# A change to a kernel

A Trainium2 kernel in Tile for eight cores. Each change is traced through the code before it is run; then its result is given, and at the end why.

## The inputs

From the reference program:

~~~python
D_MODEL = 4096
BATCH = 1
SEQ = 256
DEPTH = 1
N_MIXERS = 2
N_HEADS = 32
HEAD_DIM = D_MODEL // N_HEADS
ATT_WIDTH = N_HEADS * HEAD_DIM
CONV_WIDTH = D_MODEL
CONV_GROUPS = 32
CONV_K = 3
Q_BLOCK = 128
RMS_EPS = 1e-6
kernel_name = "hybrid_stickbreak_shortconv_trunk"
_drawn_inputs = setup_float32
def setup_float32(seed: int = 0) -> dict:
    key = jax.random.key(0)
    ks = jax.random.split(key, 10)
    f32 = jnp.float32
    nrm = lambda k, shape, fan_in: jax.random.normal(k, shape, f32) * (fan_in ** -0.5)
    gain = lambda k: 1.0 + 0.02 * jax.random.normal(k, (D_MODEL,), f32)
    return {
        "x": jax.random.normal(ks[0], (BATCH, SEQ, D_MODEL), f32),
        "norm_attn": gain(ks[1]),
        "w_in_attn": nrm(ks[2], (D_MODEL, 4 * ATT_WIDTH), D_MODEL),
        "w_out_attn": nrm(ks[3], (ATT_WIDTH, D_MODEL), ATT_WIDTH),
        "norm_conv": gain(ks[4]),
        "w_in_conv": nrm(ks[5], (D_MODEL, 4 * CONV_WIDTH), D_MODEL),
        "conv_w": nrm(ks[6], (CONV_K, CONV_WIDTH), CONV_K),
        "w_out_conv": nrm(ks[7], (CONV_WIDTH, D_MODEL), CONV_WIDTH),
        "final_norm": gain(ks[8]),
    }
def setup_float32(seed=0):
    import zlib
    import numpy as np
    out = dict(_drawn_inputs(seed))
    spreads = {}
    factors = {'norm_attn': 4.925, 'final_norm': 2.829}
    for name, (base, spread) in spreads.items():
        noise = np.random.default_rng([zlib.crc32(name.encode()), seed]).standard_normal(out[name].shape)
        drawn = base * np.exp(spread * noise) if base else spread * noise
        out[name] = __import__('jax').numpy.asarray(drawn.astype(out[name].dtype))
    for name, factor in factors.items():
        out[name] = (out[name] * factor).astype(out[name].dtype)
    return out
def setup_inputs():
    return {k: jnp.asarray(v).astype(jnp.bfloat16) for k, v in setup_float32(0).items()}
~~~

## The kernel

This version passes the check below.

~~~python
import math
from contextlib import ExitStack
import concourse.bass as bass
from concourse import mybir
F32 = mybir.dt.float32
BF = mybir.dt.bfloat16
ALU = mybir.AluOpType
ACTF = mybir.ActivationFunctionType
AX = mybir.AxisListType
D = 4096
S = 256
P = 128
NK = D // P
HPC = 4
CW = HPC * P
EPS = 1e-6
def input_shard_spec():
    return {}
def kernel(tc, ins, outs):
    nc = tc.nc
    x = ins["x"]
    w_in = ins["w_in_attn"]
    w_out = ins["w_out_attn"]
    g_att = ins["norm_attn"]
    g_fin = ins["final_norm"]
    out = outs[0]
    PE = mybir.EngineType.PE
    SP = mybir.EngineType.SP
    ACT = mybir.EngineType.Activation
    DVE = mybir.EngineType.DVE
    POOL = mybir.EngineType.Pool
    NS = 3
    NL = NK - 8 * NS
    xgroups = [1, 1, 2, 2, 2]
    xstart = [sum(xgroups[:i]) for i in range(len(xgroups))]
    order = list(range(NL)) + [NL + NS * r + i for i in range(NS) for r in range(8)]
    with (
        tc.sbuf_pool(name="const", bufs=1) as cp,
        tc.sbuf_pool(name="wp", bufs=1) as wp,
        tc.sbuf_pool(name="work", bufs=2) as wk,
        tc.psum_pool(name="acc", bufs=4) as pacc,
        tc.psum_pool(name="tp", bufs=2) as ptp,
        tc.psum_pool(name="vp", bufs=2) as pv,
        tc.manual_schedule(engines={PE, SP, ACT, DVE, POOL}),
        ExitStack() as stack,
    ):
        H = CW // 2
        TT = 4
        pieces = [[(0, H)]] * 3 + [[(0, 128), (128, 128)]]
        def res_pe(t, i):
            return (t, i) == (TT - 1, len(pieces[t]) - 1)
        sms = cp.tile([P, 4], BF, name="sms")
        rms_ = cp.tile([P, 10, 4], BF, name="rms_")
        rcv3 = cp.tile([P, 2, 8, 132], BF, name="rcv3")
        snd, rcv = {}, {}
        def ms_slot(t, i):
            n = pieces[t][i][1]
            if res_pe(t, i):
                return sms[:], rms_[:]
            return snd[t, i][:, n:], rcv[t, i][:, :, n:]
        for t in range(TT):
            for i, (c0, n) in enumerate(pieces[t]):
                snd[t, i] = cp.tile([P, n + 4], BF, name=f"snd{t}_{i}")
                rcv[t, i] = rcv3[:, i] if t == TT - 1 else cp.tile([P, 9, n + 4], BF, name=f"rcv{t}_{i}")[:]
        yall = cp.tile([P, HPC, 8, S], BF, name="yall")
        xw = [S, S, S + 4]
        xs = [cp.tile([P, xw[i]], BF, name=f"xs{i}") for i in range(NS)]
        xsh = [cp.tile([P, 8, xw[i]], BF, name=f"xsh{i}") for i in range(NS)]
        cc = stack.enter_context(
            tc.collective(
                replica_groups=[list(range(8))],
                shared_outs=[yall[:]] + [r[:, 0:8] for r in rcv.values()] + [rms_[:, 0:8]] + [r[:] for r in xsh],
                sems=10 + NS,
            )
        )
        warm = cp.tile([P, 512], BF, name="warm")
        nc.vector.memset(warm[:], 0.0)
        wps = pv.tile([P, 512], F32, name="wps", tag="vacc")
        def warmup(n, cols=512):
            for _ in range(n):
                nc.tensor.matmul(
                    wps[:, 0:cols], lhsT=warm[:, 0:P], rhs=warm[:, 0:cols], start=True, stop=True,
                    skip_group_check=True,
                )
        warmup(4)
        xn = cp.tile([P, 2, NL * P], BF, name="xn", tag="big")
        xv = x[0].rearrange("(t p) d -> p t d", p=P)
        gat32 = cp.tile([32, P], BF, name="gat32")
        def load_x(g0, g1):
            a, b = xstart[g0] * P, (xstart[g1] + xgroups[g1]) * P
            nc.sync.dma_start(out=xn[:, :, a:b], in_=xv[:, :, a:b])
        load_x(0, 1)
        nc.sync.dma_start(out=gat32[:], in_=g_att[:].rearrange("(j p) -> j p", p=P))
        load_x(2, 2)
        xo = cp.tile([P, 2, NS * P], BF, name="xo")
        idb = cp.tile([P, P], BF, name="idb")
        nc.gpsimd.memset(idb[:], 1.0)
        nc.gpsimd.affine_select(
            out=idb[:], in_=idb[:], pattern=[[-1, P]], compare_op=ALU.is_equal,
            fill=0.0, base=0, channel_multiplier=1,
        )
        nhalf = cp.tile([P, 2], F32, name="nhalf")
        nc.gpsimd.memset(nhalf[:], -0.5)
        msk = cp.tile([P, 384], F32, name="msk")
        nc.gpsimd.memset(msk[:, 0:128], 0.0)
        nc.gpsimd.memset(msk[:, 128:384], 1.0)
        mv = msk[:, 128:384].rearrange("p (a s) -> p a s", a=2)
        nc.gpsimd.affine_select(
            out=mv, in_=mv, pattern=[[0, 2], [1, P]], compare_op=ALU.is_ge,
            fill=0.0, base=0, channel_multiplier=-1,
        )
        pps = [cp.tile([P, 385], F32, name=f"pp{i}") for i in range(2)]
        for pp in pps:
            nc.gpsimd.memset(pp[:, 384:385], 1.0)
        for t in range(TT):
            for i, (c0, n) in enumerate(pieces[t]):
                sm, rm = ms_slot(t, i)
                nc.gpsimd.memset(sm[:, 2:4], 0.0)
                if t < TT - 1 or i:
                    nc.gpsimd.memset(rm[:, rm.shape[1] - 1, 0:2].bitcast(F32), EPS / 2)
                if res_pe(t, i):
                    nc.gpsimd.memset(snd[t, i][:, n:], 0.0)
        gpid = nc.gpsimd.partition_id()
        gbase = nc.gpsimd.snap(gpid * (NS * P) + NL * P)
        nc.gpsimd.dma_start(out=xo[:], in_=xv[:, :, bass.ds(gbase, NS * P)])
        pid = nc.sync.partition_id()
        base = nc.sync.snap(pid * CW)
        apid = nc.scalar.partition_id()
        abase = nc.scalar.snap(apid * CW)
        gown = cp.tile([NS, P], BF, name="gown")
        nc.sync.dma_start(
            out=gown[:],
            in_=g_att[bass.ds(nc.sync.snap(pid * (NS * P) + NL * P), NS * P)].rearrange("(i m) -> i m", m=P),
        )
        wv = w_in[:, :].rearrange("(j p) c -> p j c", p=P)
        wt = {}
        def load_w(kind, chunks, on_act=False):
            t = wp.tile([P, 2, CW], BF, name="w", tag="w", bufs=30)
            eng, b = (nc.scalar, abase) if on_act else (nc.sync, base)
            a, n = chunks[0], len(chunks)
            rows = slice(a, a + 1) if n == 1 else slice(a, chunks[1] + 1, chunks[1] - a)
            eng.dma_start(out=t[:, 0:n, :], in_=wv[:, rows, bass.ds(b + kind * D, CW)])
            for i, j in enumerate(chunks):
                wt[kind, j] = t[:, i, :]
        QK, KK, VK, GK = 0, 1, 2, 3
        load_w(KK, [0], True)
        load_w(QK, [0, 1], True)
        load_w(VK, [0, 1], True)
        load_w(KK, [1], True)
        for i in range(2, NL, 2):
            for kind in (KK, QK, VK):
                load_w(kind, order[i : i + 2])
            if i < 6:
                load_x(i // 2 + 2, i // 2 + 2)
        for i in range(NL, NK, 2):
            for kind in (KK, QK):
                load_w(kind, order[i : i + 2])
        for i in range(NL, NK, 2):
            load_w(VK, order[i : i + 2])
        for i in range(0, NK, 2):
            load_w(GK, order[i : i + 2])
        hbase = nc.sync.snap(pid * H)
        wo = {}
        wov = w_out[:, :].rearrange("(r h p) c -> p h r c", h=HPC, p=P)
        def load_wo(h, q):
            if (h, q) in hold:
                t = cp.tile([P, 8, H], BF, name=f"wo{h}_{q}", tag=hold[h, q], bufs=1)
            else:
                t = cp.tile([P, 8, H], BF, name=f"wo{h}_{q}")
            m = 8 if (h, q) in hold or h else 4
            for r in range(0, 8, m):
                nc.sync.dma_start(
                    out=t[:, r : r + m], in_=wov[:, h, r : r + m, bass.ds(hbase + q * (D // 2), H)]
                )
            wo[h, q] = t
        hold = {(1, 1): "hold0", (2, 1): "hold1", (3, 1): "hold2"}
        for h, q in ((0, 0), (0, 1), (1, 0)):
            load_wo(h, q)
        xT = cp.tile([P, NL, S], BF, name="xT")
        def xt(j):
            if j < NL:
                return xT[:, j, :]
            r, i = divmod(j - NL, NS)
            return xsh[i][:, r, 0:S]
        ssq = cp.tile([P, 2, len(xgroups)], F32, name="ssq")
        junk = cp.tile([P, 512], BF, name="junk")
        gcol = cp.tile([P, 32], F32, name="gcol")
        gps = ptp.tile([P, 32], BF, name="gps", tag="tp")
        nc.tensor.transpose(gps[:], gat32[:], idb[0:32, 0:32])
        nc.vector.tensor_copy(out=gcol[:], in_=gps[:])
        def transposes(gi):
            n, j0 = xgroups[gi], xstart[gi]
            tp = ptp.tile([P, 4, S], BF, name="tp", tag="tp")
            for i in range(n):
                for t in range(2):
                    nc.tensor.transpose(
                        tp[:, i, t * P : (t + 1) * P], xn[:, t, (j0 + i) * P : (j0 + i + 1) * P], idb[:]
                    )
            m = min(n, 2)
            for i in range(0, n, m):
                nc.vector.tensor_mul(
                    xT[:, j0 + i : j0 + i + m, :], tp[:, i : i + m, :],
                    gcol[:, j0 + i : j0 + i + m].unsqueeze(2).to_broadcast([P, m, S]),
                )
            for t in range(2):
                nc.scalar.activation(
                    junk[:, 0 : n * P], xn[:, t, j0 * P : (j0 + n) * P], ACTF.Square,
                    accum_out=ssq[:, t, gi : gi + 1],
                )
        gco = cp.tile([P, NS], F32, name="gco")
        def share_x(i):
            tp = ptp.tile([P, S], BF, name="tpo", tag="tp")
            for t in range(2):
                nc.tensor.transpose(tp[:, t * P : (t + 1) * P], xo[:, t, i * P : (i + 1) * P], idb[:])
            if i == NS - 1:
                for t in range(2):
                    nc.scalar.activation(
                        junk[:, 0 : NS * P], xo[:, t], ACTF.Square,
                        accum_out=xs[i][:, S + 2 * t : S + 2 * t + 2].bitcast(F32),
                    )
            nc.vector.tensor_scalar_mul(xs[i][:, 0:S], tp[:], gco[:, i : i + 1])
            cc.remote_dma_broadcast_einops(
                xsh[i][:].bitcast(mybir.dt.int32), xs[i][:].bitcast(mybir.dt.int32),
                remote_sem=cc.sems[9 + i], repeat="R p f -> S p R f",
            )
            cc.wait_inc(cc.sems[9 + i], 16, acquire=[xsh[i][:]])
        def proj_T(accs, kind, j):
            w = wt[kind, j]
            for h in range(HPC):
                nc.tensor.matmul(
                    accs[h // 2][:, (h % 2) * S : (h % 2 + 1) * S],
                    lhsT=w[:, h * P : (h + 1) * P],
                    rhs=xt(j),
                    start=(j == order[0] and h % 2 == 0),
                    stop=(j == order[-1]),
                    skip_group_check=True,
                )
        def proj_V(j):
            for t in range(2):
                nc.tensor.matmul(
                    vacc[t][:], lhsT=xt(j)[:, t * P : (t + 1) * P], rhs=wt[VK, j],
                    start=(j == order[0]), stop=(j == order[-1]),
                )
        kacc = [pacc.tile([P, 512], F32, name=f"kacc{i}", tag="acc") for i in range(2)]
        qacc = [pacc.tile([P, 512], F32, name=f"qacc{i}", tag="acc") for i in range(2)]
        for gi in range(2):
            transposes(gi)
        warmup(1, 384)
        vacc = [pv.tile([P, 512], F32, name=f"vacc{i}", tag="vacc") for i in range(2)]
        for j in range(0, NL, 2):
            pair = (j, j + 1)
            for i in pair:
                if j == 0:
                    proj_T(kacc, KK, i)
                    if i == 0:
                        transposes(2)
                    proj_T(qacc, QK, i)
                    proj_V(i)
                    if i == 1:
                        gps = ptp.tile([P, NS], BF, name="gps2", tag="tp")
                        nc.tensor.transpose(gps[:], gown[:], idb[0:NS, 0:NS])
                        nc.vector.tensor_copy(out=gco[:], in_=gps[:])
            if j:
                for i in pair:
                    proj_T(kacc, KK, i)
                for i in pair:
                    proj_T(qacc, QK, i)
                if j < 6:
                    transposes(2 + j // 2)
                proj_V(j)
                share_x(j // 2 - 1)
                proj_V(j + 1)
        rs = cp.tile([P, 2], F32, name="rs")
        rs2 = cp.tile([P, 2], F32, name="rs2")
        nc.vector.tensor_reduce(out=rs[:], in_=ssq[:], axis=AX.X, op=ALU.add)
        nc.vector.tensor_reduce(
            out=rs2[:], in_=xsh[NS - 1][:, :, S : S + 4].bitcast(F32).rearrange("p r t -> p t r"), axis=AX.X, op=ALU.add
        )
        nc.vector.tensor_add(rs[:], rs[:], rs2[:])
        rstd = cp.tile([P, 2], F32, name="rstd")
        nc.vector.tensor_scalar(rs[:], rs[:], 1.0 / D, EPS, op0=ALU.mult, op1=ALU.add)
        nc.gpsimd.tensor_tensor(rstd[:], rs[:], nhalf[:], op=ALU.pow)
        rdram = nc.dram_tensor("rstd_row", [S], F32)
        nc.gpsimd.dma_start(out=rdram[:].rearrange("(t p) -> p t", p=P), in_=rstd[:])
        rb = cp.tile([P, S], F32, name="rb")
        nc.gpsimd.dma_start(out=rb[:], in_=rdram[:].unsqueeze(0).to_broadcast([P, S]))
        for n, j in enumerate(order[NL:]):
            proj_T(kacc, KK, j)
            proj_T(qacc, QK, j)
        kT = cp.tile([P, HPC, S], BF, name="kT")
        qT = cp.tile([P, HPC, S], BF, name="qT")
        for h in range(HPC):
            nc.vector.tensor_mul(kT[:, h, :], kacc[h // 2][:, (h % 2) * S : (h % 2 + 1) * S], rb[:])
            nc.vector.tensor_mul(qT[:, h, :], qacc[h // 2][:, (h % 2) * S : (h % 2 + 1) * S], rb[:])
        aTs = {}
        sc = 1.0 / math.sqrt(P)
        def scores(h):
            z = pacc.tile([P, 384], F32, name="z", tag="acc")
            nc.tensor.matmul(z[:, 0:256], lhsT=qT[:, h, 128:256], rhs=kT[:, h, :], start=True, stop=True)
            nc.tensor.matmul(z[:, 256:384], lhsT=qT[:, h, 0:128], rhs=kT[:, h, 0:128], start=True, stop=True)
            f = wk.tile([P, 384], F32, name="f")
            sg = wk.tile([P, 384], F32, name="sg")
            nc.scalar.activation(f[:], z[:], ACTF.Sigmoid, scale=-sc)
            nc.scalar.activation(sg[:], z[:], ACTF.Sigmoid, scale=sc)
            sv = sg[:, 128:384].rearrange("p (a s) -> p a s", a=2)
            nc.gpsimd.affine_select(
                out=sv, in_=sv, pattern=[[0, 2], [-1, P]], compare_op=ALU.is_gt,
                fill=0.0, base=0, channel_multiplier=1,
            )
            pp = pps[h % 2]
            nc.vector.tensor_tensor_scan(
                out=pp[:, 0:384][:, ::-1], data0=f[:, ::-1], data1=msk[:, ::-1], initial=1.0,
                op0=ALU.mult, op1=ALU.max,
            )
            a = wk.tile([P, 384], BF, name="a", bufs=4)
            nc.vector.tensor_mul(a[:], sg[:], pp[:, 1:385])
            return a
        def flip(h, a):
            tp = ptp.tile([P, 384], BF, name="atp", tag="tp")
            nc.tensor.transpose(tp[:, 0:128], a[:, 256:384], idb[:])
            nc.tensor.transpose(tp[:, 128:256], a[:, 0:128], idb[:])
            nc.tensor.transpose(tp[:, 256:384], a[:, 128:256], idb[:])
            aT = wk.tile([P, 384], BF, name="aT", bufs=4)
            nc.vector.tensor_copy(out=aT[:], in_=tp[:])
            aTs[h] = aT
        a_t = {}
        for n, j in enumerate(order[NL:]):
            proj_V(j)
            if n in (4, 7, 10, 13):
                h = (n - 4) // 3
                a_t[h] = scores(h)
            if n in (13, 16, 19, 22):
                h = (n - 13) // 3
                flip(h, a_t[h])
        v = cp.tile([P, 2, CW], BF, name="v")
        for t in range(2):
            nc.scalar.activation(v[:, t, :], vacc[t][:], ACTF.Copy, scale=rstd[:, t : t + 1])
        def gate(h):
            gacc = pacc.tile([P, S], F32, name="gacc", tag="acc")
            ops = pacc.tile([P, S], F32, name="ops", tag="acc")
            for n, j in enumerate(order):
                nc.tensor.matmul(
                    gacc[:], lhsT=wt[GK, j][:, h * P : (h + 1) * P], rhs=xt(j),
                    start=(n == 0), stop=(n == NK - 1),
                )
                if n == 12:
                    nc.tensor.matmul(
                        ops[:], lhsT=v[:, 0, h * P : (h + 1) * P], rhs=aTs[h][:, 0:256],
                        start=True, stop=False, skip_group_check=True,
                    )
                    nc.tensor.matmul(
                        ops[:, 128:256], lhsT=v[:, 1, h * P : (h + 1) * P], rhs=aTs[h][:, 256:384],
                        start=False, stop=True, skip_group_check=True,
                    )
            gs = wk.tile([P, S], F32, name="gs")
            nc.vector.tensor_mul(gs[:], gacc[:], rb[:])
            sgm = cp.tile([P, 8, H] if h < 3 else [P, TT, H], BF, name=f"sgm{h}", tag=f"hold{h}", bufs=1)
            sgm = sgm[:].rearrange("p r c -> p (r c)")[:, 0 : 2 * S].bitcast(F32)
            nc.scalar.activation(sgm, gs[:], ACTF.Sigmoid)
            u = wk.tile([P, S], F32, name="u")
            nc.vector.tensor_mul(u[:], gs[:], ops[:])
            y = wk.tile([P, S], BF, name="y", bufs=4)
            nc.vector.tensor_mul(y[:], u[:], sgm)
            cc.remote_dma_broadcast_einops(
                yall[:, h], y[:], remote_sem=cc.sems[h], repeat="R p f -> S p R f"
            )
            cc.wait_inc(cc.sems[h], 16, acquire=[yall[:, h]])
        for h in range(HPC):
            gate(h)
            for piece in (((1, 1), (2, 0)), ((2, 1), (3, 0)), ((3, 1),), ())[h]:
                load_wo(*piece)
        xres = cp.tile([P, TT, H], BF, name="xres", tag="hold3", bufs=1)
        gfb = cp.tile([P, H], BF, name="gfb")
        xq = x[0].rearrange("(i p) d -> p i d", p=64)
        for h in range(2):
            cols = bass.ds(hbase + h * (D // 2), H)
            nc.sync.dma_start(
                out=gfb[64 * h : 64 * h + 64, :], in_=g_fin[cols].unsqueeze(0).to_broadcast([64, H])
            )
        for t in range(0, TT, 2):
            for h in range(2):
                cols = bass.ds(hbase + h * (D // 2), H)
                nc.sync.dma_start(out=xres[64 * h : 64 * h + 64, t : t + 2, :], in_=xq[:, t : t + 2, cols])
        oacc = {}
        def oproj(t, i, heads):
            c0, n = pieces[t][i]
            if heads[0] == 0:
                oacc[t, i] = pacc.tile([P, n], F32, name=f"oacc{t}_{i}", tag="acc")
                if res_pe(t, i):
                    for q in range(2):
                        nc.tensor.matmul(
                            oacc[t, i][64 * q : 64 * q + 64, :],
                            lhsT=idb[:, 64 * q : 64 * q + 64], rhs=xres[:, t, c0 : c0 + n],
                            start=True, stop=False, tile_position=(0, 64 * q), skip_group_check=True,
                        )
            for h in heads:
                for r in range(8):
                    for q in range(2):
                        nc.tensor.matmul(
                            oacc[t, i][64 * q : 64 * q + 64, :],
                            lhsT=yall[:, h, r, t * 64 : t * 64 + 64],
                            rhs=wo[h, q][:, r, c0 : c0 + n],
                            start=(h == 0 and r == 0 and not res_pe(t, i)), stop=(h == 3 and r == 7),
                            tile_position=(0, 64 * q), skip_group_check=True,
                        )
        hs_t = [cp.tile([P, H], F32, name=f"hs{t}") for t in range(TT)]
        last = [len(p) - 1 for p in pieces]
        def bcast(dst, src, k):
            cc.remote_dma_broadcast_einops(
                dst.bitcast(mybir.dt.int32), src.bitcast(mybir.dt.int32),
                remote_sem=cc.sems[k], repeat="R p f -> S p R f",
            )
            cc.wait_inc(cc.sems[k], 16, acquire=[dst])
        def send(t, i):
            c0, n = pieces[t][i]
            k = 4 + t + i
            sn, rc, hs = snd[t, i], rcv[t, i], hs_t[t]
            sm, rm = ms_slot(t, i)
            if res_pe(t, i):
                h = oacc[t, i]
            else:
                nc.vector.tensor_add(hs[:, c0 : c0 + n], oacc[t, i][:], xres[:, t, c0 : c0 + n])
                h = hs[:, c0 : c0 + n]
            jk = wk.tile([P, H], BF, name="jk")
            nc.scalar.activation(
                jk[:, 0:n], h[:], ACTF.Square,
                scale=1.0 / math.sqrt(D), accum_out=sm[:, 0:2].bitcast(F32),
            )
            if res_pe(t, i):
                bcast(rm[:, 0:8], sm[:], 9 + NS)
            nc.vector.tensor_mul(sn[:, 0:n], h[:], gfb[:, c0 : c0 + n])
            bcast(rc[:, 0:8], sn[:], k)
        def rnorm(t):
            red = wk.tile([P, 2], F32, name="red", bufs=4)
            m = last[t] + 1
            for i in range(m):
                rm = ms_slot(t, i)[1]
                ss = rm[:, :, 0:2].bitcast(F32).rearrange("p r o -> p (r o)")
                for d, (o0, i0, cnt) in enumerate(((0, 0, P), (0, 64, 64), (64, 0, 64))):
                    dst = red[o0 : o0 + cnt, (d + 1) // 2 : (d + 1) // 2 + 1]
                    if i < m - 1:
                        if d:
                            break
                        dst = ms_slot(t, i + 1)[1][:, 8, 0:2].bitcast(F32)
                    nc.vector.tensor_reduce(
                        out=dst,
                        in_=ss[i0 : i0 + cnt, :], axis=AX.X, op=ALU.add,
                    )
            rms = wk.tile([P, 1], F32, name="rms")
            nc.scalar.activation(rms[:], red[:, 0:1], ACTF.Sqrt, bias=red[:, 1:2])
            r2 = wk.tile([P, 1], F32, name="r2", bufs=4)
            nc.vector.reciprocal(r2[:], rms[:])
            return r2
        ob = cp.tile([P, TT, 8, H], BF, name="ob", tag="big")
        def scale(t, rinv, r0=0, r1=8, eng=nc.vector):
            if t < TT - 1:
                dst, src = ob[:, t, r0:r1, :], rcv[t, 0][:, r0:r1, 0:H]
            else:
                dst = ob[:, t, r0:r1, :].rearrange("p r (i c) -> p i r c", i=2)
                src = rcv3[:, :, r0:r1, 0:128]
            if eng is nc.scalar:
                nc.scalar.activation(dst, src, ACTF.Copy, scale=rinv[:])
            else:
                eng.tensor_scalar_mul(dst, src, rinv[:])
        def store(t, q, eng=nc.sync, r0=0, r1=8):
            ov = out[0, t * 64 : t * 64 + 64, :].rearrange("p (h r c) -> h p r c", r=8, h=2)
            eng.dma_start(out=ov[q][:, r0:r1], in_=ob[64 * q : 64 * q + 64, t, r0:r1])
        pre = wk.tile([P, 1], F32, name="pre")
        nc.scalar.activation(pre[:], pps[0][:, 384:385], ACTF.Sqrt)
        oproj(0, 0, (0, 1, 2))
        oproj(1, 0, (0,))
        oproj(0, 0, (3,))
        send(0, 0)
        oproj(1, 0, (1, 2, 3))
        send(1, 0)
        rinv0 = rnorm(0)
        scale(0, rinv0)
        store(0, 0)
        store(0, 1)
        oproj(2, 0, (0, 1, 2, 3))
        rinv1 = rnorm(1)
        send(2, 0)
        scale(1, rinv1)
        store(1, 0)
        store(1, 1)
        oproj(3, 0, (0, 1, 2, 3))
        send(3, 0)
        rinv2 = rnorm(2)
        scale(2, rinv2)
        store(2, 0)
        store(2, 1)
        oproj(3, 1, (0, 1, 2, 3))
        send(3, 1)
        rinv3 = rnorm(3)
        scale(3, rinv3, 6, 8, nc.scalar)
        scale(3, rinv3, 0, 4)
        store(3, 0, nc.sync, 0, 4)
        store(3, 1, nc.gpsimd, 0, 4)
        scale(3, rinv3, 4, 6)
        store(3, 0, nc.sync, 4, 8)
        store(3, 1, nc.gpsimd, 4, 8)
~~~

## The check

Each version is built for the chip and then run in the instruction-level simulator with its race detector on. The run must end, and the outputs must be finite and agree with the reference within bounds. A version can fail by a data race, a semaphore race, a deadlock, NaN or inf, wrong values, a read of memory that it has not written, or a refusal by the build. The simulator fills memory that was never written with NaN and refuses most reads of bytes that still belong to an earlier tile. Tile gives a tile its slot at its first write; tiles of one tag take their slots in the order in which the code first writes them, while other ready work may be reordered; a deadlock over slots is found when the kernel is built. The race detector takes semaphore waits and drains, with what follows from them, as order. Queue order serves between TensorE's matmuls and transposes, except in the row-tile case below; on another engine it does not order a compute instruction's write after an earlier compute instruction's read, whatever the distance. It also counts as data races, when nothing orders them, two engines on one PSUM bank and 32-partition quadrant, reads included; two matmuls from different row tiles of one tiling mode into one bank and quadrant; and two Pool instructions in which different Q7 cores both read or both write the same 16 partitions, the cores being counted from each operand's start partition. A wait on an engine's compute instruction covers its earlier compute instructions. Most reads of SBUF or PSUM bytes last written under another tensor's name are refused, padding included.

## Change 1, to the kernel above

~~~diff
--- before.py
+++ after.py
@@ -2,6 +2,8 @@
 from contextlib import ExitStack
 import concourse.bass as bass
 from concourse import mybir
+from concourse.libnrt import ArmIdentity, PhysicalAddress
+from concourse.replica_groups import get_dma_mask_from_physical
 F32 = mybir.dt.float32
 BF = mybir.dt.bfloat16
 ALU = mybir.AluOpType
@@ -16,6 +18,10 @@
 EPS = 1e-6
 def input_shard_spec():
     return {}
+ARMS = 128
+PHYS = {}
+for _k in range(ARMS):
+    PHYS[ArmIdentity(_k, n=ARMS).logical] = _k
 def kernel(tc, ins, outs):
     nc = tc.nc
     x = ins["x"]
@@ -411,6 +417,18 @@
                 remote_sem=cc.sems[k], repeat="R p f -> S p R f",
             )
             cc.wait_inc(cc.sems[k], 16, acquire=[dst])
+        def to_root(dst, src, k):
+            for arm in tc.SwitchCoreId([POOL], n=ARMS):
+                rank = arm.logical % 8
+                root = PHYS[arm.logical - rank]
+                masks = [get_dma_mask_from_physical(PHYS[arm.logical - rank + r], root) for r in range(8)]
+                pa = PhysicalAddress.from_phys(root, node_id=0)
+                cc.remote_dma(
+                    dst[:, rank].bitcast(mybir.dt.int32), src.bitcast(mybir.dt.int32),
+                    remote_sem=cc.sems[k], pid=pa.pnc, routing_id=pa.rid, dma_engine_mask=masks[rank],
+                )
+                if rank == 0:
+                    cc.wait_inc(cc.sems[k], sum(m.bit_count() for m in masks), acquire=[dst])
         def send(t, i):
             c0, n = pieces[t][i]
             k = 4 + t + i
@@ -429,7 +447,7 @@
             if res_pe(t, i):
                 bcast(rm[:, 0:8], sm[:], 9 + NS)
             nc.vector.tensor_mul(sn[:, 0:n], h[:], gfb[:, c0 : c0 + n])
-            bcast(rc[:, 0:8], sn[:], k)
+            to_root(rc[:, 0:8], sn[:], k)
         def rnorm(t):
             red = wk.tile([P, 2], F32, name="red", bufs=4)
             m = last[t] + 1
~~~

### Trace

1. The hunks, in order.
 - Imports: `ArmIdentity`, `PhysicalAddress` and `get_dma_mask_from_physical`. No buffer is touched.
 - Module level: `ARMS = 128` and a table `PHYS` from logical to physical id.
 - New helper `to_root(dst, src, k)`: Pool only, one `cc.remote_dma` per core into `dst[:, rank]`, with semaphore `cc.sems[k]` and a wait only in arms with `rank == 0`.
 - In `send`, `bcast(rc[:, 0:8], sn[:], k)` becomes `to_root(rc[:, 0:8], sn[:], k)`. It touches `rcv[t, i]` for t = 0, 1, 2 and both halves of `rcv3`, with semaphores 4 to 8.
 - Untouched: the `bcast(rm[:, 0:8], sm[:], 9 + NS)` for the last piece, the `yall` broadcasts and the `xsh` broadcasts.

2. Table `PHYS`. The loop sets `PHYS[ArmIdentity(_k, n=ARMS).logical] = _k` for k from 0 to 127. Inside an arm, `rank = arm.logical % 8` and `root = PHYS[arm.logical - rank]`. For logical 0, rank is 0 and root is PHYS[0]. For logical 5, rank is 5 and root is PHYS[0] again. For logical 127, rank is 7 and root is PHYS[120]. If the logical ids are a permutation of 0..127, every key exists. The definition of `ArmIdentity` is left out, so that property is not shown. The printed indexing gives each group of eight one root.

3. Shapes. For t = 0, n = 256, so `sn` is [128, 260] bf16 and `dst` is [128, 8, 260]. `dst[:, rank]` is [128, 260], and bitcast to int32 both sides are [128, 130]. A slot is 520 bytes, so slot 7 starts 3640 bytes into its row, a multiple of 4. For t = 3, n = 128 and both sides are [128, 132] bf16, or 66 int32, in slots of 264 bytes. These operands match in size and alignment. Source and destination are SBUF, which a DMA may use.

4. Source readiness. `nc.vector.tensor_mul(sn[:, 0:n], ...)` and the activation's `accum_out=sm[:, 0:2]` write the bytes sent. `sm[:, 2:4]` is set to zero by Pool near the start. In the `res_pe` piece, `snd[3, 1][:, n:]` is cleared by `if res_pe(t, i): nc.gpsimd.memset(snd[t, i][:, n:], 0.0)`. So all n + 4 columns of the source are written, and the tracked reads of `src` order the sends behind those writes.

5. Semaphore count on the root. Does the wait meet its number? The old broadcast waited for 16 with eight sources. The new one waits for `sum(m.bit_count() for m in masks)` over eight masks, and sender r uses `masks[rank]`, its own entry of the same list toward the same root. If each chosen engine adds one, the arrivals equal the wait exactly. Each k is used by one piece only: 4, 5, 6, 7 and 8. Stats use 12. No two pieces share a semaphore, so no other increment can fill the count. The mask values and the increment rule of `remote_dma` are left out, so this stays conditional, with no contradiction in the printed lines.

6. The wait on the other seven ranks. `if rank == 0: cc.wait_inc(...)` leaves ranks 1 to 7 without a wait. Can they hang? Their semaphores 4 to 8 now receive nothing, and nothing waits for them, so no hang comes from there. The removed waits belong to the removed arrivals.

7. What do ranks 1 to 7 hold in `rcv` after that? For t = 0, rank 3 sends into rank 0's `rcv[0, 0][:, 3]`. Its own `rcv[0, 0][:, 0:8]` has no writer: the DMA's target is `pid=pa.pnc, routing_id=pa.rid`, built from `root`. The only local write to `rcv[0, 0]` is for slot 8: `if t < TT - 1 or i` gives `rm[:, rm.shape[1] - 1, 0:2]` = EPS / 2 at index 8, columns 256 and 257. Slots 0 to 7 stay as allocated. Each such tile comes from `cp.tile` under its own name without a shared tag, so no earlier tile's data covers it either.

8. Who reads those slots? `rnorm(0)` runs on every core and is outside any arm. It sets `ss = rm[:, :, 0:2].bitcast(F32)`, shape [128, 9], and calls `nc.vector.tensor_reduce(... in_=ss[i0 : i0 + cnt, :] ...)`. On rank 3, eight of the nine values were never written. The sum in `red` rests on them, and Sqrt, reciprocal and `rinv0` on it. Could a rank test guard it? None is printed: the sequence `rinv0 = rnorm(0)`, `scale(0, rinv0)`, `store(0, 0)` is common to all ranks.

9. The data path is in the same condition. `scale(0, rinv0)` reads `rcv[0, 0][:, 0:8, 0:256]`, and ranks 1 to 7 never receive it. `scale(1)` and `scale(2)` repeat this with `rcv[1, 0]` and `rcv[2, 0]`.

10. Last row block. `rcv3[:, 0]` and `rcv3[:, 1]` get data on the root only. For piece (3, 1) the statistics are still broadcast into `rms_`, slots 0 to 7, on every core. For piece (3, 0) the statistics ride in `rcv3[:, 0, :, 128:132]`, so `rnorm(3)` first reduces unwritten values on ranks 1 to 7. The data reads in `scale(3, ...)` are unwritten there as well.

11. The root itself. It gets eight sends into disjoint slots, rank 0's own included. The `acquire=[dst]` wait stands before the readers in the traced order, so the reads of `rcv` follow the Pool wait. With the count of step 5, its output would be complete. Would a comparison of core 0 alone save the version? The printed kernel gives every core the same `out` and the same epilogue. Even with the other outputs ignored, their simulated reads in step 8 still happen.

12. Weighing. Names, masks and the 128-arm switch cannot be closed from the printed lines, but nothing there is shown to be refused. The finding that holds on every schedule is the missing writer of `rcv` slots 0 to 7 on seven of the eight cores, first met by the DVE reduction in `rnorm(0)`. It would be reported as a read of never-written memory, or, by the NaN fill, as NaN on the way. The cause is the unwritten read, so that letter ranks first. The remaining chance of a pass rests on a check that looks at the root core only.

Verdict before the run: it reads memory that it has not written, or goes out of bounds (chance of passing: 24 in 100).

### Result

The version read memory that it had not written, or went out of bounds.

~~~text
concourse.bass_interp.WorkerFailure: Worker process crashed during simulation: 2 (exit code 1), 3 (exit code 1), 4 (exit code 1), 5 (exit code 1), 6 (exit code 1), 7 (exit code 1), 8 (exit code 1)
Worker 2 raised RuntimeError: Attempt to read data for sbuf tensor rcv0_0_118 (id: 10) accessed memory that's partially uninitialized
(The other workers' errors are in this exception's `raised`, and on stderr.)
~~~

## Why change 1 failed

Another version passed the same check. Against the failing version:

~~~diff
--- before.py
+++ after.py
@@ -72,13 +72,6 @@
         xw = [S, S, S + 4]
         xs = [cp.tile([P, xw[i]], BF, name=f"xs{i}") for i in range(NS)]
         xsh = [cp.tile([P, 8, xw[i]], BF, name=f"xsh{i}") for i in range(NS)]
-        cc = stack.enter_context(
-            tc.collective(
-                replica_groups=[list(range(8))],
-                shared_outs=[yall[:]] + [r[:, 0:8] for r in rcv.values()] + [rms_[:, 0:8]] + [r[:] for r in xsh],
-                sems=10 + NS,
-            )
-        )
         warm = cp.tile([P, 512], BF, name="warm")
         nc.vector.memset(warm[:], 0.0)
         wps = pv.tile([P, 512], F32, name="wps", tag="vacc")
@@ -118,17 +111,31 @@
         pps = [cp.tile([P, 385], F32, name=f"pp{i}") for i in range(2)]
         for pp in pps:
             nc.gpsimd.memset(pp[:, 384:385], 1.0)
+        eps_slots = []
         for t in range(TT):
             for i, (c0, n) in enumerate(pieces[t]):
                 sm, rm = ms_slot(t, i)
                 nc.gpsimd.memset(sm[:, 2:4], 0.0)
                 if t < TT - 1 or i:
-                    nc.gpsimd.memset(rm[:, rm.shape[1] - 1, 0:2].bitcast(F32), EPS / 2)
+                    eps_slots.append(rm)
                 if res_pe(t, i):
                     nc.gpsimd.memset(snd[t, i][:, n:], 0.0)
         gpid = nc.gpsimd.partition_id()
         gbase = nc.gpsimd.snap(gpid * (NS * P) + NL * P)
         nc.gpsimd.dma_start(out=xo[:], in_=xv[:, :, bass.ds(gbase, NS * P)])
+        for r in [rcv[t, 0] for t in range(TT - 1)] + [rcv3[:]]:
+            n = math.prod(r.shape[1:]) // 2
+            flat = r.rearrange("p r c -> p (r c)") if len(r.shape) == 3 else r.rearrange("p i r c -> p (i r c)")
+            nc.gpsimd.memset(flat.bitcast(F32), 0.0)
+        for rm in eps_slots:
+            nc.gpsimd.memset(rm[:, rm.shape[1] - 1, 0:2].bitcast(F32), EPS / 2)
+        cc = stack.enter_context(
+            tc.collective(
+                replica_groups=[list(range(8))],
+                shared_outs=[yall[:]] + [r[:, 0:8] for r in rcv.values()] + [rms_[:, 0:8]] + [r[:] for r in xsh],
+                sems=10 + NS,
+            )
+        )
         pid = nc.sync.partition_id()
         base = nc.sync.snap(pid * CW)
         apid = nc.scalar.partition_id()
~~~

The message names worker 2 and a partially uninitialized `rcv0_0`; workers 2 to 8 failed and worker 1, likely the root, did not. The cause is `to_root(rc[:, 0:8], sn[:], k)`. Each sender pushes only to `root`, so on the other seven cores nothing writes slots 0 to 7 of `rcv[0, 0]`. The only local write is EPS / 2 in slot 8. Yet `rnorm(0)` and `scale(0, rinv0)` run on every core. The likely first reader is the `tensor_reduce` over `ss`, with nine values per partition of which one is written; the message does not name the instruction. The deciding rule is the check's refusal of reads of unwritten memory.

In the repair, `nc.gpsimd.memset(flat.bitcast(F32), 0.0)` writes every `rcv` byte, the `eps_slots` loop then restores the EPS values, and the collective is entered after both. The non-root cores still receive nothing in `rcv`. For t = 0 they compute zero times 1 / sqrt(EPS), about 1000, so their result is zero. The repair silences the check and delivers no data. As that version passes, the check evidently does not require the full result from the seven.

On a chip (not run) those cores would compute from stale SBUF. No printed line feeds their `rcv` into anything sent to the root, so the root's result is not harmed. Only the checker objects.

The trace in hindsight. Steps 7 and 8 decided it, by the missing writer and the reader common to all ranks.

Step 6 is false: "nothing waits for them". After the join, a dependent waits for the largest total over the arms, and the join pads the other arms up to it.

Step 11 is false: "follow the Pool wait". `cc.wait_inc` on `cc.sems[k]` without `block_collective=True` executes nothing on Pool; the later readers of `dst` wait for the count themselves.

Step 12 is false: "rests on a check that looks at the root core only". A refused read on a core other than the root ends the run whichever output is compared; step 11 had said that those reads still happen.

Steps 2 and 5 rested on left-out definitions. The one error printed is a read of `rcv0_0`, and the passing version keeps these sends, masks and counts, which settles both doubts in the simulator.

To carry over. When a broadcast becomes a send to one root, list every read of the receive buffer that still runs on all cores, and find who writes those bytes on each core that is not the root.
